# Rescheduling of the modulation GEMV stream, the V projection's token order, weight prefetch, and the tail of the first layer's output projection

A Trainium2 kernel in Tile, reviewed for correctness before it was run.

## The reference

~~~python
import math
import jax, jax.numpy as jnp
from jax import lax
import numpy as np
D_MODEL = 2048
BATCH = 1
SEQ = 512
DEPTH = 2
GRID_W = 64
CTX_LEN = 256
D_MIX = D_MODEL
D_CONV = D_MIX // 4
D_ATTN = D_MIX // 2
D_POOL = D_MIX // 4
N_HEADS = 8
V_DIM = D_ATTN // N_HEADS
QK_DIM = V_DIM // 2
ATTN_SCALE = QK_DIM ** -0.5
Q_BLOCK = 128
CONV_W = 3
POOL_WINDOWS = (2, 4, 8, 16)
N_POOL_GROUPS = 4
POOL_GROUP = D_POOL // N_POOL_GROUPS
ROPE_THETA = 10000.0
LN_EPS = 1e-5
RMS_EPS = 1e-5
DEEPNORM_ALPHA = (2 * DEPTH) ** 0.25
DEEPNORM_BETA = (8 * DEPTH) ** -0.25
SPLIT_SIZES = (D_CONV, D_CONV, D_CONV, D_CONV, D_ATTN, D_ATTN, D_ATTN, D_ATTN, D_POOL, D_POOL)
SPLIT_POINTS = tuple(int(s) for s in np.cumsum(SPLIT_SIZES)[:-1])
D_IN = sum(SPLIT_SIZES)
ATT_K_OFF = 4 * D_CONV + D_ATTN
ATT_V_END = 4 * D_CONV + 3 * D_ATTN
kernel_name = 'hybrid_parallel_heads_dit_block'
def _layernorm(x, g, b):
    xf = x.astype(jnp.float32)
    mu = jnp.mean(xf, axis=-1, keepdims=True)
    var = jnp.mean(jnp.square(xf - mu), axis=-1, keepdims=True)
    return ((xf - mu) * lax.rsqrt(var + LN_EPS) * g + b).astype(x.dtype)
def _qk_heads(t):
    return t.reshape(t.shape[0], t.shape[1], N_HEADS, 2, QK_DIM)
def _v_heads(t):
    return t.reshape(t.shape[0], t.shape[1], N_HEADS, V_DIM)
def _rope_axial(x, rows, cols):
    half = QK_DIM // 2
    n = half // 2
    inv = ROPE_THETA ** (-jnp.arange(n, dtype=jnp.float32) / n)
    def rot(v, pos):
        ang = pos.astype(jnp.float32)[:, None] * inv
        cos = jnp.cos(ang)[None, :, None, None, :]
        sin = jnp.sin(ang)[None, :, None, None, :]
        v1, v2 = v[..., :n], v[..., n:]
        return jnp.concatenate([v1 * cos - v2 * sin, v1 * sin + v2 * cos], axis=-1)
    xf = x.astype(jnp.float32)
    return jnp.concatenate([rot(xf[..., :half], rows), rot(xf[..., half:], cols)], axis=-1).astype(x.dtype)
def _diff_attn(qb, k_all, v_all, lam):
    s = jnp.einsum('bqhid,bkhid->bhiqk', qb.astype(jnp.float32) * ATTN_SCALE, k_all.astype(jnp.float32))
    p = jax.nn.softmax(s, axis=-1)
    a = p[:, :, 0] - lam * p[:, :, 1]
    return jnp.einsum('bhqk,bkhe->bqhe', a.astype(v_all.dtype), v_all)
def _diff_subln(o, g, lam_init):
    of = o.astype(jnp.float32)
    y = of * lax.rsqrt(jnp.mean(jnp.square(of), axis=-1, keepdims=True) + RMS_EPS) * g * (1.0 - lam_init)
    return y.reshape(o.shape[0], o.shape[1], D_ATTN).astype(o.dtype)
def _short_conv(u, b_gate, c_gate, g, w):
    v = c_gate * u
    T = u.shape[1]
    vp = jnp.pad(v, ((0, 0), (1, 1), (0, 0)))
    y = vp[:, :T] * w[0] + vp[:, 1:T + 1] * w[1] + vp[:, 2:] * w[2]
    return jax.nn.silu(g) * (b_gate * y)
def _multiscale_pool(u, g, pool_w_l, pool_scale_l):
    B, T, _ = u.shape
    ug = u.reshape(B, T, N_POOL_GROUPS, POOL_GROUP).astype(jnp.float32)
    csum = jnp.concatenate([jnp.zeros_like(ug[:, :1]), jnp.cumsum(ug, axis=1)], axis=1)
    t = jnp.arange(T)
    diffs = []
    for gi, w in enumerate(POOL_WINDOWS):
        lo = jnp.clip(t - w // 2, 0, T)
        hi = jnp.clip(t + w - w // 2, 0, T)
        mean = (csum[:, hi, gi] - csum[:, lo, gi]) / (hi - lo).astype(jnp.float32)[None, :, None]
        diffs.append(mean - ug[:, :, gi])
    d = jnp.stack(diffs, axis=2).astype(u.dtype)
    y = jnp.einsum('btgc,gcd->btgd', d, pool_w_l).reshape(B, T, D_POOL) * pool_scale_l
    return jax.nn.silu(g) * y
def _mix_output(parts, att, lam_init, conv_w_l, subln_g_l, pool_w_l, pool_scale_l, w_out_l):
    cu, cb, cc, cg, _q, _k, _v, ag, pu, pg = parts
    y_conv = _short_conv(cu, cb, cc, cg, conv_w_l)
    y_attn = jax.nn.silu(ag) * _diff_subln(att, subln_g_l, lam_init)
    y_pool = _multiscale_pool(pu, pg, pool_w_l, pool_scale_l)
    return jnp.concatenate([y_conv, y_attn, y_pool], axis=-1) @ w_out_l
def setup_inputs(seed: int = 0) -> dict:
    key = jax.random.key(seed)
    ks = jax.random.split(key, 18)
    f32 = jnp.float32
    def nrm(k, shape, s):
        return s * jax.random.normal(k, shape, f32)
    return {
        'x': nrm(ks[0], (BATCH, SEQ, D_MODEL), 1.0),
        'c': nrm(ks[1], (BATCH, D_MODEL), 1.0),
        'ctx': nrm(ks[2], (BATCH, CTX_LEN, D_MODEL), 1.0),
        'c_ctx': nrm(ks[3], (D_MODEL,), 1.0),
        'w_mod': nrm(ks[4], (DEPTH, D_MODEL, 3 * D_MODEL), 0.5 * D_MODEL ** -0.5),
        'b_mod': nrm(ks[5], (DEPTH, 3 * D_MODEL), 0.02),
        'w_in': nrm(ks[6], (DEPTH, D_MODEL, D_IN), D_MODEL ** -0.5),
        'conv_w': nrm(ks[7], (DEPTH, CONV_W, D_CONV), CONV_W ** -0.5),
        'lam_q1': nrm(ks[8], (DEPTH, QK_DIM), 0.1),
        'lam_k1': nrm(ks[9], (DEPTH, QK_DIM), 0.1),
        'lam_q2': nrm(ks[10], (DEPTH, QK_DIM), 0.1),
        'lam_k2': nrm(ks[11], (DEPTH, QK_DIM), 0.1),
        'subln_g': 1.0 + nrm(ks[12], (DEPTH, V_DIM), 0.02),
        'pool_w': nrm(ks[13], (DEPTH, N_POOL_GROUPS, POOL_GROUP, POOL_GROUP), POOL_GROUP ** -0.5),
        'pool_scale': 1.0 + nrm(ks[14], (DEPTH, D_POOL), 0.02),
        'w_out': nrm(ks[15], (DEPTH, D_MIX, D_MODEL), DEEPNORM_BETA * D_MIX ** -0.5),
        'ln_g': 1.0 + nrm(ks[16], (DEPTH, D_MODEL), 0.02),
        'ln_b': nrm(ks[17], (DEPTH, D_MODEL), 0.02),
    }
def reference(x, c, ctx, c_ctx, w_mod, b_mod, w_in, conv_w, lam_q1, lam_k1, lam_q2, lam_k2,
              subln_g, pool_w, pool_scale, w_out, ln_g, ln_b):
    B, L, _ = x.shape
    ROWS = L // GRID_W
    rows = jnp.repeat(jnp.arange(ROWS, dtype=jnp.int32), GRID_W)
    cols = jnp.broadcast_to(jnp.arange(GRID_W, dtype=jnp.int32)[None, :], (ROWS, GRID_W)).reshape(-1)
    n_blk = L // Q_BLOCK
    xl, xc = x, ctx
    for l in range(DEPTH):
        last = l == DEPTH - 1
        sh_l, sc_l, g_l = jnp.split(jax.nn.silu(c) @ w_mod[l] + b_mod[l], 3, axis=-1)
        sh_c, sc_c, g_c = jnp.split(jax.nn.silu(c_ctx) @ w_mod[l] + b_mod[l], 3, axis=-1)
        hl = xl * (1.0 + sc_l[:, None, :]) + sh_l[:, None, :]
        hc = xc * (1.0 + sc_c) + sh_c
        lam_init = 0.8 - 0.6 * math.exp(-0.3 * l)
        lam = (jnp.exp(jnp.sum(lam_q1[l].astype(jnp.float32) * lam_k1[l].astype(jnp.float32)))
               - jnp.exp(jnp.sum(lam_q2[l].astype(jnp.float32) * lam_k2[l].astype(jnp.float32)))
               + lam_init)
        parts_l = jnp.split(hl @ w_in[l], SPLIT_POINTS, axis=-1)
        ql = _rope_axial(_qk_heads(parts_l[4]), rows, cols)
        kl = _rope_axial(_qk_heads(parts_l[5]), rows, cols)
        vl = _v_heads(parts_l[6])
        if last:
            kc, vc = jnp.split(hc @ w_in[l][:, ATT_K_OFF:ATT_V_END], 2, axis=-1)
            parts_c = None
        else:
            parts_c = jnp.split(hc @ w_in[l], SPLIT_POINTS, axis=-1)
            kc, vc = parts_c[5], parts_c[6]
        kc = _qk_heads(kc)
        vc = _v_heads(vc)
        k_all = jnp.concatenate([kc, kl], axis=1)
        v_all = jnp.concatenate([vc, vl], axis=1)
        q_blocks = ql.reshape(B, n_blk, Q_BLOCK, N_HEADS, 2, QK_DIM).swapaxes(0, 1)
        att_l = lax.map(lambda qb: _diff_attn(qb, k_all, v_all, lam), q_blocks)
        att_l = att_l.swapaxes(0, 1).reshape(B, L, N_HEADS, V_DIM)
        out_l = _mix_output(parts_l, att_l, lam_init, conv_w[l], subln_g[l], pool_w[l], pool_scale[l], w_out[l])
        xl_new = _layernorm(DEEPNORM_ALPHA * xl + g_l[:, None, :] * out_l, ln_g[l], ln_b[l])
        if not last:
            att_c = _diff_attn(_qk_heads(parts_c[4]), kc, vc, lam)
            out_c = _mix_output(parts_c, att_c, lam_init, conv_w[l], subln_g[l], pool_w[l], pool_scale[l], w_out[l])
            xc = _layernorm(DEEPNORM_ALPHA * xc + g_c * out_c, ln_g[l], ln_b[l])
        xl = xl_new
    return xl
_drawn_inputs = setup_inputs
def setup_inputs(seed=0):
    import zlib
    import numpy as np
    out = dict(_drawn_inputs(seed))
    spreads = {}
    factors = {'ctx': 4.754,
     'b_mod': 6.663,
     'lam_q1': 8.0,
     'lam_k1': 8.0,
     'lam_q2': 8.0,
     'lam_k2': 8.0,
     'subln_g': 53.605,
     'pool_scale': 59.621}
    for name, (base, spread) in spreads.items():
        noise = np.random.default_rng([zlib.crc32(name.encode()), seed]).standard_normal(out[name].shape)
        drawn = base * np.exp(spread * noise) if base else spread * noise
        out[name] = __import__('jax').numpy.asarray(drawn.astype(out[name].dtype))
    for name, factor in factors.items():
        out[name] = (out[name] * factor).astype(out[name].dtype)
    return out
~~~

## The kernel before

This version passed the check below.

Parts that the change does not touch are left out, as marked.

~~~python
import math
from collections import deque
import numpy as np
import concourse.bass as bass
import concourse.tile as tile
from concourse import mybir
from concourse.masks import make_identity
F32 = mybir.dt.float32
F32R = mybir.dt.float32r
BF16 = mybir.dt.bfloat16
AF = mybir.ActivationFunctionType
ALU = mybir.AluOpType
AX = mybir.AxisListType
P = 128
D = 2048
KT = D // P
L = 512
C = 256
T = L + C
NH = 8
ALPHA = 4 ** 0.25
EPS = 1e-5
LAM_INIT = [0.8 - 0.6 * math.exp(-0.3 * l) for l in range(2)]
M_CU, M_CB, M_CC, M_CG, M_Q, M_K, M_AG, M_PU, M_PG = 0, 4, 8, 12, 16, 24, 32, 40, 44
PAIRS = [0, 1, 2, 3, 4, 6, 7, 5]
KCH = 512
NKC = D // KCH
MSPLIT = 24
LAG = 2000
LV, LH0, LG, LH1 = 0, -500, -500, 1000
RH1 = 0.25
RG = 1.0
JB = 5
JD = D - JB * P
class Timed:
    def __init__(self, eng, cost):
        self.eng, self.cost, self.t = eng, cost, 0.0
    def __getattr__(self, name):
        fn = getattr(self.eng, name)
        def timed(*a, **k):
            self.t += self.cost(name, a, k)
            return fn(*a, **k)
        return timed
def free_size(ap):
    n = 1
    for d in ap.shape[1:]:
        n *= d
    return n
def dve_cost(name, a, k):
    if name == "memset":
        return 0.0
    n = free_size(k["in_" if name in ("tensor_reduce", "bn_stats") else "out"])
# ... lines 53 to 57 left out
def body(tc, A, out):
    nc = tc.nc
    V, PE = Timed(nc.vector, dve_cost), Timed(nc.tensor, pe_cost)
    S, G, SP = nc.scalar, nc.gpsimd, nc.sync
    with tc.tile_pool(name="sb", bufs=1) as sb, tc.tile_pool(
        name="ps", bufs=1, space=bass.MemoryType.PSUM
    ) as psp, tc.tile_pool(name="dr", bufs=1, space=bass.MemoryType.DRAM) as dr, tc.manual_schedule():
        def st(shape, name, dt=F32, tag=None, bufs=1):
            return sb.tile(shape, dt, name=name, tag=tag or name, bufs=bufs)
# ... lines 67 to 86 left out
        pw = st([P, P], "pw")
        jk = st([P, KCH], "jk", BF16)
        neglam = st([P, 2], "neglam")
        sc1 = st([P, KT, 2], "sc1")
# ... lines 91 to 101 left out
        lat = [psp.tile([P, 512], F32, name=f"lat{i}") for i in range(2)]
        cps = [psp.tile([P, 512], F32, name=f"cps{i}") for i in range(2)]
        SS = [psp.tile([P, 2, 512], F32, name=f"SS{i}") for i in range(2)]
        vsc = [dr.tile([P, 6, 2, 512], F32R, name=f"vsc{j}") for j in range(2)]
        ysc = dr.tile([KT, P, T], F32, name="ysc")
        gsc = dr.tile([3, D], F32, name="gsc")
        nsc = dr.tile([L, D], F32, name="nsc")
        srow, hrow = (dr.tile([2, D], F32, name=n_) for n_ in ("srow", "hrow"))
# ... lines 110 to 113 left out
        class WStream:
            BUFS, RAW = 4, 5
# ... lines 116 to 122 left out
            def dma(self, n=1):
                while n and len(self.raws) < self.raw and self.nd < len(wseq):
                    r = st([P, 512], f"raw{self.nd}", tag="raw", bufs=self.RAW)
                    SP.dma_start(out=r, in_=wseq[self.nd])
                    self.raws.append(r)
                    self.nd += 1
                    n -= 1
            def _split(self, dst=None):
                if not self.raws:
                    self.dma()
                r = self.raws.popleft()
                if dst is None:
                    h = st([P, 512], f"wh{self.ns}", F32R, tag="wh", bufs=self.BUFS)
                    l = st([P, 512], f"wl{self.ns}", F32R, tag="wl", bufs=self.BUFS)
# ... lines 137 to 142 left out
                return h, l
            def ahead(self):
                while self.ring < self.nf + self.look and self.ns < len(wseq) and self.ns not in extra:
                    self.subs.append(self._split())
                    self.ring += 1
            def get(self):
                self.ahead()
                return self.subs.popleft()
            def side(self, dst):
                assert self.ns in extra
                return self._split(dst)
            def done(self, n=1):
                self.nf += n
        W = WStream()
        att = deque()
        modq = deque()
        def step(q):
            while q:
                try:
                    next(q[0])
                    return True
                except StopIteration:
                    q.popleft()
            return False
        slotn = [0]
        left = [0]
# ... lines 169 to 171 left out
        def later(dt, fn):
            due.setdefault(slotn[0] + dt, []).append(fn)
        def pump(n=1):
            for _ in range(n):
# ... lines 176 to 180 left out
                credit[0] = min(credit[0] + rate[0], 3.0)
                if modq and credit[0] >= 1 and V.t < PE.t - left[0]:
                    credit[0] -= 1
                    step(modq)
# ... lines 185 to 220 left out
        CYC = [[2, 2, 2, 2, 3, 2, 2, 5], [2, 2, 2, 2, 3, 2, 2, 5]]
        def layer_tiles(l):
            i = 0
            r = []
            for h, n in enumerate(CYC[l]):
                o = xs[i:i + n]
                i += n
                r.append([M_Q + h, M_K + h] + (o[:1] + [M_AG + h] + o[1:] if h < NH - 1 else o + [M_AG + h]))
            assert i == len(xs)
            return r
        lt = [layer_tiles(l) for l in range(2)]
        SIDE = [(1, 3), (1, 6)] + [(2, j) for j in range(8)]
        NSIDE = len(SIDE)
        LP = 12
        for l in range(2):
# ... lines 236 to 240 left out
            for ch in range(4):
                so = [2 * p + i for p in PAIRS for i in range(2)]
                if l and ch == 3:
                    so = so[NSIDE:]
                for n_, k_ in enumerate(so):
                    wseq.append(A["wo"][l, ch, k_])
                    if l and n_ % 2 and (ch, n_ // 2) in SIDE:
                        extra.add(len(wseq))
                        i = SIDE.index((ch, n_ // 2))
                        wseq.append(A["wo"][l, 3, 2 * PAIRS[i // 2] + i % 2])
        accs = [lat[0], lat[1], SS[0][:, 0], SS[0][:, 1], SS[1][:, 0], SS[1][:, 1]]
        ready = [[0], [1], [], [2, 3], [], [4, 5]]
# ... lines 253 to 256 left out
        def mm3(o, hi, lo, rhi, rlo, first, last):
            PE.matmul(o, lhsT=hi, rhs=rhi, start=first, stop=False)
            PE.matmul(o, lhsT=hi, rhs=rlo, start=False, stop=False)
            PE.matmul(o, lhsT=lo, rhs=rhi, start=False, stop=last)
        def tokmm(slots, subs, toks, first, last):
            for t in toks:
                for i, (s, w) in enumerate(zip(slots, subs)):
                    hi, lo = stat(s, t)
                    mm3(accs[t], hi, lo, w[0], w[1], first and i == 0, last and i == len(subs) - 1)
        NB = 4
        def mod_load(n):
            w, (p_, k) = wb[n % NB], divmod(n, KT)
            SP.dma_start(out=w[:, 0:JB * P].rearrange("p (j c) -> p j c", c=P), in_=A["wm0a"][p_, k])
            SP.dma_start(out=w[:, JB * P:D], in_=A["wm0b"][p_, k])
            SP.dma_start(out=cv[:, n % 3, 0:T], in_=A["xT"][k])
        def mod_mm(n):
            for j in range(JB):
# ... lines 274 to 279 left out
        def mod_sum(n):
            p_, k = divmod(n, KT)
            a = (sh if p_ else sc1)[:, k]
            V.scalar_tensor_tensor(out=a, in0=cps[n % 2][:, 0:2], scalar=0.5, in1=a, op0=ALU.mult, op1=ALU.add)
        def to_rows(cols, rows):
            for i, r in enumerate((bst.rearrange("p a b c -> p (a b c)"), acc.rearrange("p a b -> p (a b)"))):
                ps = cps[i][0:16, 2:2 + P]
                PE.transpose(ps, cols[:, :, i], ident)
                S.copy(out=r[0:16, 0:P], in_=ps)
                G.dma_start(out=rows[i].rearrange("(t p) -> t p", p=P), in_=r[0:16, 0:P])
        lats = [lat[0], lat[1], SS[0][:, 0], SS[0][:, 1]]
        ctxs = [SS[1][:, i // 2, (i % 2) * C:(i % 2) * C + C] for i in range(4)]
        rawt = [pp[:, i] for i in range(3)] + [raw4]
        def startup():
            SP.dma_start(out=scol, in_=A["ct"])
            one = cs[0:1, 1, 0:P]
            row1 = wb[3][0:1, 0:JD]
            SP.dma_start(out=row1, in_=A["crow"][1:2, JB * P:])
            SP.dma_start(out=srows[0], in_=A["crow"][0:1, JB * P:].to_broadcast([P, JD]))
            for n in range(3):
                mod_load(n)
                W.dma()
            V.tensor_scalar(out=b1, in0=bm[:, 16:32], scalar1=1.0, scalar2=None, op0=ALU.add)
            V.memset(one, 1.0)
            silu2_into(scol, hA)
            silu2_into(srows[0], pp.rearrange("p a b -> p (a b)")[:, 0:JD])
            for j in range(0, JD, 512):
                e = min(j + 512, JD)
                dst, ps = srows[1][:, j:e], accs[j // 512][:, 0:e - j]
                PE.matmul(ps, lhsT=one, rhs=row1[:, j:e], start=True, stop=True)
                S.activation(out=dst, in_=ps, func=AF.Tanh, scale=0.5)
                V.scalar_tensor_tensor(out=dst, in0=dst, scalar=1.0, in1=ps, op0=ALU.add, op1=ALU.mult)
# ... lines 312 to 316 left out
            for n in range(2 * KT):
# ... lines 318 to 334 left out
                if n == KT:
                    for i in range(4):
                        S.copy(out=rawt[i][:, 0:L], in_=lats[i])
                    for i in range(4):
                        S.copy(out=rawt[i][:, L:T], in_=ctxs[i])
                w = W.get()
                if n + 3 < 2 * KT:
                    mod_load(n + 3)
# ... lines 343 to 345 left out
                if p_:
                    for t in range(6):
                        tokmm([k], [w], [t], k == 0, k == KT - 1)
                        for i in ready[t] if k == KT - 1 else ():
                            e0(i)
                else:
                    for i in range(4):
                        c = slice(i * P, i * P + P)
                        mm3(lats[i], w[0][:, c], w[1][:, c], hhl[k], hll[k], k == 0, k == KT - 1)
                    for i in range(4):
                        c = slice(i * P, i * P + P)
                        mm3(ctxs[i], w[0][:, c], w[1][:, c], hhc[k], hlc[k], k == 0 and i % 2 == 0, k == KT - 1 and i % 2 == 1)
                W.done()
                if n == 1:
                    lambdas()
                if n == 2 * KT - 4:
                    W.raw = W.RAW
                    W.look = W.BUFS
            to_rows(sh, hrow)
        bv = mv.rearrange("p a b -> p (a b)")[:, 0:8].rearrange("p (a b) -> p a b", b=2)
        conv_left = [4]
        def conv_first():
            def tile(i):
                for j, (a, b) in enumerate(((0, L), (L, T))):
                    S.activation(out=rawt[i][:, a:b], in_=rawt[i][:, a:b], func=AF.Identity, bias=bv[:, i, j:j + 1], scale=1.0)
            def ev(i):
                ev_x(0, first4[i], rawt[i][:, 0:L], rawt[i][:, L:T])
                conv_left[0] -= 1
            for d, fn, i in ((1, tile, 0), (2, ev, 0), (2, tile, 1), (3, ev, 1), (4, tile, 2), (5, tile, 3), (8, ev, 2), (9, ev, 3)):
                later(d, lambda fn=fn, i=i: fn(i))
            later(11, lambda: alloc_o(0))
            yield
        def mod_gen(tiles, nv, kcs, buf, rows=None):
            sbm, rawm, jk = buf
            wts, dst, scale = (A["wmbg"], acc, 0.5) if rows is None else (A["wxt"], bv, 1.0)
            first = (lambda t: bm[:, 32 + t:33 + t]) if rows is None else (lambda t: 0.0)
            rows = srow if rows is None else rows
            items = [(kc, t) for kc in kcs for t in tiles]
            def load(i):
                SP.dma_start(out=rawm[i % 2], in_=wts[items[i][0], items[i][1]])
            for i in range(2):
                load(i)
            i = 0
            for kc in kcs:
                SP.dma_start(out=sbm[:, 0:nv], in_=rows.rearrange("(o a) b -> o a b", o=1)[:, 0:nv, kc * KCH:(kc + 1) * KCH].to_broadcast([P, nv, KCH]))
                for _ in range(3):
                    yield
                for t in tiles:
                    for j in range(nv):
                        a = dst[:, t, j:j + 1]
                        V.tensor_tensor_reduce(out=jk[j], in0=rawm[i % 2], in1=sbm[:, j], scale=scale,
                                               scalar=first(t) if kc == 0 else a,
                                               op0=ALU.mult, op1=ALU.add, accum_out=a)
                        if j == nv - 1 and i + 2 < len(items):
                            load(i + 2)
                        yield
                    i += 1
        def mod_buf(l):
            m5 = st([P, 2048], f"m5_{l}", tag="z5")
            return (m5[:, 0:1024].rearrange("p (a b) -> p a b", a=2), [m5[:, 1024:1536], m5[:, 1536:2048]], Z["jk"])
        def mod_buf2():
            f = cv.rearrange("p a b -> p (a b)")
            return (f[:, 0:1024].rearrange("p (a b) -> p a b", a=2), [f[:, 1024:1536], f[:, 1536:2048]],
                    [pp[:, j, 512:768].bitcast(BF16) for j in range(2)])
        class Cvt:
            def __init__(self):
                self.free = deque([0, 1, 2])
                self.held = []
            def take(self):
                i = self.free.popleft()
                self.held.append(i)
                return i
            def give(self, i):
                self.held.remove(i)
                self.free.append(i)
        cvt = Cvt()
        Z = {}
        lo_, hi_ = slice(0, 64), slice(64, 128)
        def alloc_head_tiles(l):
# ... lines 425 to 433 left out
            K = Z["K"]
            Z["Kl"] = [(K[:, 2, 0:512], K[:, 2, 512:T]), (q[:, 2 * T:2 * T + 512], v[:, 14 * P:16 * P])]
            G.memset(rq, 0.0)
            for part, rows in zip(Z["Kl"], (hi_, lo_)):
                for x, c in zip(part, (slice(0, 512), slice(512, T))):
                    S.copy(out=x[rows], in_=rq[rows, c])
        def alloc_o(l):
            Z["o"] = st([P, 3, T], f"o_{l}", tag="z4")
        def v_evac(l, ch):
            def flat(x):
                return x.rearrange("p a b -> p (a b)")
            stg = [Z["vf"][:, 0:1024], Z["Qf"][:, 0:1024], flat(Z["K"])[:, 0:1024]]
            stg += [flat(Z["a"].rearrange("p a b c -> p (a b) c"))[:, 1024 * j:1024 * j + 1024] for j in range(3)]
            def ev(t):
                x = stg[t]
                S.copy(out=x[:, 0:512], in_=accs[t])
                V.tensor_sub(out=x[:, 512:1024], in0=accs[t], in1=x[:, 0:512].bitcast(F32))
                SP.dma_start(out=vsc[ch][:, t].rearrange("p s e -> p (s e)").bitcast(F32), in_=x.bitcast(F32))
            return ev
        def v_phase(l, ch, pre=None):
            ev = v_evac(l, ch)
            for j in range(8):
                w = [W.get(), W.get()]
                if pre:
                    pre(j)
                for n, t in enumerate(range(6) if j else (0, 1, 4, 5, 2, 3)):
                    tokmm([2 * j, 2 * j + 1], w, [t], j == 0, j == 7)
                    pump()
                    if j == 7:
                        for i in ready[t]:
                            ev(i)
                W.done(2)
        lb = [0]
        ssn = [0]
        sbusy = [False, False]
        def next_S():
            ssn[0] += 1
            assert not sbusy[ssn[0] % 2]
            sbusy[ssn[0] % 2] = True
            return SS[ssn[0] % 2]
        def free_S(s):
            i = [x is s for x in SS].index(True)
            assert sbusy[i]
            sbusy[i] = False
        scores_left = [0]
        sag = [-1]
        tail = [0]
        def attention(l, h):
            Q, K, a, v, o = Z["Q"], Z["K"], Z["a"], Z["v"], Z["o"]
            for j in range(2):
                G.dma_start(out=v[:, j], in_=vsc[h // 4][:, :, j, (h % 4) * P:(h % 4 + 1) * P])
            assert not conv_left[0]
            nu = 2 if l else 3
            ntok = nu * 256
            acts = {}
            def at(t, fn):
                acts.setdefault(t, []).append(fn)
            def score(t, qt, i):
                box = {}
# ... lines 493 to 496 left out
                def mm():
# ... lines 498 to 505 left out
                    for ap, kh, kl in parts:
                        PE.matmul(ap, lhsT=Q[:, i, qs], rhs=kh, start=True, stop=False)
                        PE.matmul(ap, lhsT=Q[:, i, qs], rhs=kl, start=False, stop=True)
                    scores_left[0] -= 1
                def ex():
                    sv = box["s"]
                    V.tensor_reduce(out=sm[:, i:i + 1], in_=sv, axis=AX.X, op=ALU.max, negate=True)
                    S.activation(out=po, in_=sv, func=AF.Exp,
                                 bias=sm[:, i:i + 1], scale=1.0, accum_out=sm[:, 2 + i:3 + i])
                    free_S(box["t"])
                def norm():
                    p0 = pp[:, qt % 2, 0:w]
                    V.reciprocal(out=sm[:, 4:6], in_=sm[:, 2:4])
                    V.tensor_mul(out=sm[:, 5:6], in0=sm[:, 5:6], in1=neglam[:, l:l + 1])
                    V.tensor_scalar(out=p0, in0=p0, scalar1=sm[:, 4:5], scalar2=None, op0=ALU.mult)
                    V.scalar_tensor_tensor(out=p0, in0=po, scalar=sm[:, 5:6], in1=p0, op0=ALU.mult, op1=ALU.add)
                at(t, mm)
# ... lines 523 to 546 left out
            def pvmm(t, u):
# ... lines 548 to 551 left out
                def mm():
                    pv = box["p"] = cps[(lb[0] + 1) % 2][:, 256:512]
                    for j, kt in enumerate(kts):
                        mm3(pv, v[:, 0, kt], v[:, 1, kt], a[:, 0, kt], a[:, 1, kt], j == 0, j == n - 1)
                def ev():
                    S.copy(out=o[:, 0, c], in_=box["p"])
                    S.activation(out=o[:, 1, c], in_=box["p"], func=AF.Square)
                at(t, mm)
                at(t + dv, ev)
            nq = 2 * nu
            scores_left[0] = 2 * nq
            t, gs, gt, gp, dx, dn, dc, dl, dv, ge, gf = PAR[l]
            for qt in range(nq):
                score(t, qt, 0)
                t += gs
                if qt >= 3 and qt % 2:
                    pvmm(t, qt // 2 - 1)
                    t += gp
# ... lines 570 to 585 left out
            w = ntok // 2
            s = next_S() if h < NH - 1 or l else None
            ps = [s[:, j] if s is not None else cps[j] for j in range(2)]
            for j in range(2):
                PE.matmul(ps[j][:, 0:w], lhsT=ones, rhs=o[:, 1, j * w:j * w + w], start=True, stop=True)
            yield
            for j in range(2):
                S.activation(out=o[:, 1, j * w:j * w + w], in_=ps[j][:, 0:w], func=AF.Sqrt, bias=epsc, scale=1.0)
            if s is not None:
                free_S(s)
            yield
# ... lines 597 to 606 left out
        PAR = [(10, 3, 4, 2, 2, 4, 2, 3, 2, 2, 6), (7, 3, 2, 0, 1, 2, 1, 2, 1, 2, 3)]
        def mtile(l, m, ctx, hook=None):
            lb[0] += 1
            pl = lat[lb[0] % 2]
# ... lines 611 to 651 left out
        def ev_q(l, h, pl, pc):
            ctx = l == 0
            n = T if ctx else L
            Q = Z["Q"]
# ... lines 656 to 668 left out
        def ev_k(l, h, pl, pc):
            K = Z["K"]
# ... lines 671 to 687 left out
        def ev_x(l, m, pl, pc):
            ctx = l == 0
            n = T if ctx else L
            if m < 16:
# ... lines 692 to 698 left out
                elif kind == 0:
# ... lines 700 to 704 left out
                    for ps, a, b in segs(pl, pc, ctx):
                        o = base[a]
                        V.tensor_mul(out=v[:, o:o + b - a], in0=c[:, a:b], in1=ps)
                    def taps(js, done):
                        for j in js:
                            for ps, a, b in segs(pl, pc, ctx):
# ... lines 711 to 737 left out
            elif m >= M_PU and m < M_PG:
# ... lines 739 to 779 left out
                def fin():
                    dst = st_["nxt"]
                    for ps, a, b in segs(pl, pc, ctx):
                        PE.matmul(ps, lhsT=pw, rhs=dst[:, off[a]:off[a] + b - a], start=True, stop=True)
                    ng = l * 4 + g + 1
                    if ng < 8:
# ... lines 786 to 836 left out
        def h_affine():
            for i in range(2):
                V.tensor_scalar(out=hA[:, :, i], in0=acc[:, 32:48, i], scalar1=1.0, scalar2=None, op0=ALU.add)
                V.tensor_mul(out=hB[:, :, i], in0=hA[:, :, i], in1=lnc[:, 1])
                V.tensor_add(out=hB[:, :, i], in0=hB[:, :, i], in1=acc[:, 16:32, i])
# ... lines 842 to 848 left out
        cur = [0]
        def ln_stat(t):
            V.bn_aggr(out=mv[:, t], in_=bst[:, t].rearrange("p a b -> p (a b)"))
            r, m = rst[:, t:t + 1], nmr[:, t:t + 1]
            S.activation(out=r, in_=mv[:, t, 1:2], func=AF.Sqrt, bias=epsc, scale=1.0)
            V.reciprocal(out=r, in_=r)
            V.scalar_tensor_tensor(out=m, in0=mv[:, t, 0:1], scalar=-1.0, in1=r, op0=ALU.mult, op1=ALU.mult)
        def ln_half(z, t, i, eng):
            r, m, c = rst[:, t:t + 1], nmr[:, t:t + 1], z[t][:, i * 1024:i * 1024 + 1024]
            if eng is V:
# ... lines 859 to 861 left out
        def h_step(z, k, which):
            toks = range(4) if which == 0 else (4, 5)
            n = L if which == 0 else C
            ps = cps[k % 2]
            for i, t in enumerate(toks):
                PE.transpose(ps[:, i * P:(i + 1) * P], z[t][:, k * P:(k + 1) * P], ident)
            hf = pp[:, k % 3, 0:n]
# ... lines 869 to 875 left out
            V.tensor_sub(out=hl, in0=hf, in1=hh.bitcast(F32))
        def h_all(z, ev):
            rest = {3: lambda: ev(4), 5: lambda: ev(5), 7: lambda: (ln_stat(4), ln_stat(5))}
            for n, (t, i) in enumerate(((4, 0), (4, 1), (5, 0), (5, 1))):
                rest[9 + 2 * n] = lambda t=t, i=i: ln_half(z, t, i, V if i else S)
            for k in range(KT):
                h_step(z, k, 0)
                if k in rest:
                    rest[k]()
                yield
            for k in range(KT):
                h_step(z, k, 1)
                yield
        hq = deque()
        def gemm2(l):
            ctx = l == 0
            ntk = 6 if ctx else 4
            z = {}
            src = A["xn"] if l == 0 else nsc
            if l:
                accs[2:4] = cps
            rdy = ready if ctx else [[t] for t in range(4)]
            for ch in range(4):
                if ctx and ch == 1:
                    mb = mod_buf2()
                    modq.append(mod_gen(range(MSPLIT, 48), 2, (2,), mb))
                    modq.append(mod_gen(range(16, 48), 2, (3,), mb))
                cc = slice(ch * 512, ch * 512 + 512)
                gB, gC, gD = cs[:, 0], cs[:, 1], rq[:, 0:512]
                def zload(t, cc=cc):
                    if t not in z:
                        assert t < 4 or not att
                        z[t] = st([P, D], f"z{l}_{t}", tag=f"z{t}")
                    G.dma_start(out=z[t][:, cc], in_=src[t * P:(t + 1) * P, cc])
                def gload(cc=cc):
                    G.dma_start(out=gB, in_=gsc[2 * l:2 * l + 1, cc].to_broadcast([P, 512]))
                    if ctx:
                        G.dma_start(out=gC, in_=gsc[1:2, cc].to_broadcast([P, 512]))
                    else:
                        G.dma_start(out=gC, in_=A["ln_g"][0:1, cc].to_broadcast([P, 512]))
                        G.dma_start(out=gD, in_=A["ln_b"][0:1, cc].to_broadcast([P, 512]))
                def prep(t, cc=cc):
                    zp = z[t][:, cc]
                    V.tensor_mul(out=zp, in0=zp, in1=gC)
                    V.tensor_add(out=zp, in0=zp, in1=gD)
                def ev(t, ch=ch, cc=cc, stats=True):
                    zp = z[t][:, cc]
                    xp = pp[:, t % 3, 0:512]
                    V.tensor_mul(out=xp, in0=accs[t], in1=gB if t < 4 or l else gC)
                    V.scalar_tensor_tensor(out=zp, in0=zp, scalar=ALPHA, in1=xp, op0=ALU.mult, op1=ALU.add)
                    if stats:
                        bn(t, ch, zp)
                def bn(t, ch, zp):
                    V.bn_stats(out=bst[:, t, ch, :], in_=zp)
                last = ch == 3
                first = NSIDE if l and last else 0
                npair = (KT - first) // 2 if not last or l else 6
                zl = [[], [0], [1], [2], [3], [4, 5], [], []] if npair > 4 else [[0, 1], [2, 3], []]
                for j in range(npair):
                    w = [W.get(), W.get()]
                    if l and (ch, j) in SIDE:
                        i = len(side)
                        if i == 0:
                            more = st([P, 2, 2, 512], "more", F32R, tag="cv")
                        if i < 2:
                            dst = (more[:, i, 0], more[:, i, 1])
                        else:
                            dst = tuple(x[:, 2 * i - 4:2 * i - 2, :].rearrange("p a b -> p (a b)") for x in hca)
                        side.append(W.side(dst))
                    if ch == 0:
                        for s in range(3, 7) if j == 0 else (2 * j + 5, 2 * j + 6):
                            if s < KT:
                                y_dma(s, ctx)
                    if j == (1 if npair > 4 else 0):
                        gload()
                    for t in zl[j]:
                        if t < ntk:
                            zload(t)
                            if l:
                                later(LP if ch == 0 else 4, lambda t=t: prep(t))
                    for t in range(ntk):
                        tokmm(range(first + 2 * j, first + 2 * j + 2), w, [t], j == 0, not last and j == 7)
                        for i in rdy[t] if not last and j == 7 else ():
                            ev(i, stats=False)
                            later(3 + i, lambda t=i, ch=ch, zp=z[i][:, cc]: bn(t, ch, zp))
                        if ch == 0:
                            pump()
                            if t in (1, 2) and 2 <= 2 * j + 1 + t < KT and (j or t == 2):
                                y_split(2 * j + 1 + t, ctx)
                        elif ctx or t % 2:
                            pump()
                    W.done(2)
                    if ch == 0:
                        pump()
            flush()
            S.activation(out=rst[:, 0:1], in_=epsc, func=AF.Sqrt)
            if ctx:
                assert not modq
                h_affine()
                w = [W.get() for _ in range(4)]
                for t in range(5):
                    tokmm([12, 13, 14, 15], w, [t], False, True)
                    for i in rdy[t]:
                        ev(i)
                        ln_stat(i)
                        ln_half(z, i, 0, S)
                        ln_half(z, i, 1, V if i == 3 else S)
                        G.dma_start(out=nsc[i * P:(i + 1) * P, :], in_=z[i])
                hq.append(h_all(z, ev))
                for i in range(4):
                    tokmm([12 + i], [w[i]], [5], False, i == 3)
                    W.done()
                    W.ahead()
                    if i >= 2:
                        step(hq)
            else:
                fg = st([P, D], "fg", tag="z4")
                fb = st([P, D], "fb", tag="z5")
                G.dma_start(out=fg, in_=A["ln_g"][1:2, :].to_broadcast([P, D]))
                G.dma_start(out=fb, in_=A["ln_b"][1:2, :].to_broadcast([P, D]))
                hv = [slice(i * 1024, i * 1024 + 1024) for i in range(2)]
                for t in range(4):
                    tokmm(range(NSIDE), side, [t], False, True)
                    ev(t)
                    V.bn_aggr(out=mv[:, t], in_=bst[:, t].rearrange("p a b -> p (a b)"))
                    r = rst[:, t:t + 1]
                    S.activation(out=r, in_=mv[:, t, 1:2], func=AF.Sqrt, bias=epsc, scale=1.0)
                    own = hv[:1] if t < 2 else hv
                    for c in own:
                        V.scalar_tensor_tensor(out=z[t][:, c], in0=z[t][:, c], scalar=mv[:, t, 0:1], in1=fg[:, c],
                                               op0=ALU.subtract, op1=ALU.mult)
                    V.reciprocal(out=r, in_=r)
                    if t < 2:
                        c, m = hv[1], nmr[:, t:t + 1]
                        V.scalar_tensor_tensor(out=m, in0=mv[:, t, 0:1], scalar=-1.0, in1=r, op0=ALU.mult, op1=ALU.mult)
                        S.activation(out=z[t][:, c], in_=z[t][:, c], func=AF.Identity, scale=r, bias=m)
                        G.tensor_mul(out=z[t][:, c], in0=z[t][:, c], in1=fg[:, c])
                        G.tensor_add(out=z[t][:, c], in0=z[t][:, c], in1=fb[:, c])
                    for c in own:
                        V.scalar_tensor_tensor(out=z[t][:, c], in0=z[t][:, c], scalar=r, in1=fb[:, c], op0=ALU.mult, op1=ALU.add)
                    for c in hv:
                        SP.dma_start(out=out[t * P:(t + 1) * P, c], in_=z[t][:, c])
        side = []
        for l in range(2):
            ctx = l == 0
            cur[0] = l
            if l == 0:
                startup()
                mb = mod_buf(0)
                modq.append(mod_gen(range(4), 2, range(NKC), mb, hrow))
                modq.append(conv_first())
                modq.append(mod_gen(range(0, 16), 2, range(NKC), mb))
                modq.append(gate_row(0, 0, 0))
                modq.append(gate_row(0, 1, 1))
                modq.append(mod_gen(range(16, 48), 2, range(2), mb))
                modq.append(mod_gen(range(16, MSPLIT), 2, (2,), mb))
            else:
                for k in range(KT):
                    step(hq)
                    wh, wl = W.get()
                    for i in range(4):
                        c = slice(i * P, i * P + P)
                        mm3(lats[i], wh[:, c], wl[:, c], hhl[k], hll[k], k == 0, k == KT - 1)
                    W.done()
                ev_x(1, M_CC, lats[0], None)
                ev_x(1, M_CU, lats[1], None)
                flush()
                ev_x(1, M_CB, lats[2], None)
                ev_x(1, M_CG, lats[3], None)
                alloc_head_tiles(1)
                def more(j):
                    step(hq)
                    step(hq)
                v_phase(1, 0, more)
# ... lines 1050 to 1058 left out
            else:
                G.dma_start(out=pw, in_=A["pool_w"][0, 0])
            for i, n_ in enumerate(("cos", "sin")):
                G.dma_start(out=cs[:, i], in_=A[n_])
            if l:
                modq.append(mod_gen(range(48, 64), 1, range(NKC), mod_buf(1)))
                modq.append(gate_row(48, 0, 2))
            for c in lt[l]:
                for m in c:
                    isk = M_K <= m < M_AG
                    mtile(l, m, ctx or isk, ylh if m == lt[l][-1][-1] else None)
            while tail[0] < NH:
                step(att)
            tail[0] = 0
            while step(modq):
                pass
            flush()
# ... lines 1076 to 1078 left out
def _layout(i):
# ... lines 1080 to 1093 left out
    bg = np.concatenate([wm[0][:, 2 * D:], wm[1]], 1)
    r["wmbg"] = ca(bg.reshape(NKC, KCH, 64, P).transpose(0, 2, 3, 1))
    r["bm"] = ca(f("b_mod").reshape(96, P).T)
    wi = f("w_in")
    na = np.concatenate([wi[:, :, :4096], wi[:, :, 5120:]], 2)
    r["wa"] = ca(na.reshape(2, 4, 4, P, 48, P).transpose(0, 4, 1, 3, 2, 5)).reshape(2, 48, 4, P, 512)
    r["wx"] = ca(na.reshape(2, KT, P, 12, 4, P)[:, :, :, [2, 0, 1, 3], 0]).reshape(2, KT, P, 512)
    r["wxt"] = ca(r["wx"][0].reshape(NKC, KCH, 4, P).transpose(0, 2, 3, 1))
    r["wv"] = ca(wi[:, :, 4096:5120].reshape(2, KT, P, 2, 512).transpose(0, 3, 1, 2, 4))
    r["wo"] = ca(f("w_out").reshape(2, KT, P, 4, 512).transpose(0, 3, 1, 2, 4))
# ... lines 1104 to 1115 left out
    d = p % 64
    pos = np.where((d // 32 == 0)[:, None], (t // 64)[None], (t % 64)[None]).astype(np.float32)
    ang = pos * inv[d % 16][:, None]
    r["cos"] = np.cos(ang).astype(np.float32)
    r["sin"] = (np.sin(ang) * np.where(d % 32 < 16, -1.0, 1.0)[:, None]).astype(np.float32)
    e = np.zeros((4, 16), np.float32)
    for gi in range(4):
# ... lines 1123 to 1129 left out
def kernel(**inputs):
    import concourse.bacc as _bacc
    from concourse.bass_utils import run_bass_kernel_spmd as _run
    nc = _bacc.Bacc("TRN2", target_bir_lowering=False, num_devices=1)
    lay = _layout(inputs)
    arrays, aps = {}, {}
    for name, a in lay.items():
        arrays[f"in_{name}_dram"] = a
        aps[name] = nc.dram_tensor(f"in_{name}_dram", a.shape, mybir.dt.from_np(a.dtype), kind="ExternalInput").ap()
    o = nc.dram_tensor("out_0_dram", (L, D), F32, kind="ExternalOutput").ap()
# ... lines 1140 to 1144 left out
~~~

## The change

The change removes stalls without altering the arithmetic. It moves four modulation tiles of chunk 2 from the output projection into the earlier head phase, loads each broadcast row with its own DMA, and gives those loads more pump slots to land. The V projection keeps its special first-pass token order only where the second layer needs it, and the weight stream splits ahead again right after each side weight. At the end of the first layer's output projection, tokens 2 and 3 finish first so that their layer norm overlaps the matmuls of tokens 0 and 1.

~~~diff
--- before.py
+++ after.py
@@ -24,9 +24,9 @@
 M_CU, M_CB, M_CC, M_CG, M_Q, M_K, M_AG, M_PU, M_PG = 0, 4, 8, 12, 16, 24, 32, 40, 44
 PAIRS = [0, 1, 2, 3, 4, 6, 7, 5]
 KCH = 512
 NKC = D // KCH
-MSPLIT = 24
+MSPLIT = 28
 LAG = 2000
 LV, LH0, LG, LH1 = 0, -500, -500, 1000
 RH1 = 0.25
 RG = 1.0
@@ -374,9 +374,9 @@
             for d, fn, i in ((1, tile, 0), (2, ev, 0), (2, tile, 1), (3, ev, 1), (4, tile, 2), (5, tile, 3), (8, ev, 2), (9, ev, 3)):
                 later(d, lambda fn=fn, i=i: fn(i))
             later(11, lambda: alloc_o(0))
             yield
-        def mod_gen(tiles, nv, kcs, buf, rows=None):
+        def mod_gen(tiles, nv, kcs, buf, rows=None, gap=3):
             sbm, rawm, jk = buf
             wts, dst, scale = (A["wmbg"], acc, 0.5) if rows is None else (A["wxt"], bv, 1.0)
             first = (lambda t: bm[:, 32 + t:33 + t]) if rows is None else (lambda t: 0.0)
             rows = srow if rows is None else rows
@@ -386,10 +386,11 @@
             for i in range(2):
                 load(i)
             i = 0
             for kc in kcs:
-                SP.dma_start(out=sbm[:, 0:nv], in_=rows.rearrange("(o a) b -> o a b", o=1)[:, 0:nv, kc * KCH:(kc + 1) * KCH].to_broadcast([P, nv, KCH]))
-                for _ in range(3):
+                for j in range(nv):
+                    SP.dma_start(out=sbm[:, j], in_=rows[j:j + 1, kc * KCH:(kc + 1) * KCH].to_broadcast([P, KCH]))
+                for _ in range(gap):
                     yield
                 for t in tiles:
                     for j in range(nv):
                         a = dst[:, t, j:j + 1]
@@ -455,9 +456,9 @@
             for j in range(8):
                 w = [W.get(), W.get()]
                 if pre:
                     pre(j)
-                for n, t in enumerate(range(6) if j else (0, 1, 4, 5, 2, 3)):
+                for t in (0, 1, 4, 5, 2, 3) if pre and not j else range(6):
                     tokmm([2 * j, 2 * j + 1], w, [t], j == 0, j == 7)
                     pump()
                     if j == 7:
                         for i in ready[t]:
@@ -897,10 +898,10 @@
             rdy = ready if ctx else [[t] for t in range(4)]
             for ch in range(4):
                 if ctx and ch == 1:
                     mb = mod_buf2()
-                    modq.append(mod_gen(range(MSPLIT, 48), 2, (2,), mb))
-                    modq.append(mod_gen(range(16, 48), 2, (3,), mb))
+                    modq.append(mod_gen(range(MSPLIT, 48), 2, (2,), mb, gap=5))
+                    modq.append(mod_gen(range(16, 48), 2, (3,), mb, gap=5))
                 cc = slice(ch * 512, ch * 512 + 512)
                 gB, gC, gD = cs[:, 0], cs[:, 1], rq[:, 0:512]
                 def zload(t, cc=cc):
                     if t not in z:
@@ -941,8 +942,9 @@
                             dst = (more[:, i, 0], more[:, i, 1])
                         else:
                             dst = tuple(x[:, 2 * i - 4:2 * i - 2, :].rearrange("p a b -> p (a b)") for x in hca)
                         side.append(W.side(dst))
+                        W.ahead()
                     if ch == 0:
                         for s in range(3, 7) if j == 0 else (2 * j + 5, 2 * j + 6):
                             if s < KT:
                                 y_dma(s, ctx)
@@ -970,18 +972,25 @@
             flush()
             S.activation(out=rst[:, 0:1], in_=epsc, func=AF.Sqrt)
             if ctx:
                 assert not modq
+                w = [W.get() for _ in range(4)]
+                def done(i):
+                    ev(i)
+                    ln_stat(i)
+                    ln_half(z, i, 0, S)
+                    ln_half(z, i, 1, V if i == 1 else S)
+                    G.dma_start(out=nsc[i * P:(i + 1) * P, :], in_=z[i])
+                for c in range(2):
+                    for t in (2, 3):
+                        tokmm(range(12 + 2 * c, 14 + 2 * c), w[2 * c:2 * c + 2], [t], False, c == 1)
+                done(2)
+                done(3)
+                for t in (0, 1):
+                    tokmm([12, 13, 14, 15], w, [t], False, True)
+                    done(t)
                 h_affine()
-                w = [W.get() for _ in range(4)]
-                for t in range(5):
-                    tokmm([12, 13, 14, 15], w, [t], False, True)
-                    for i in rdy[t]:
-                        ev(i)
-                        ln_stat(i)
-                        ln_half(z, i, 0, S)
-                        ln_half(z, i, 1, V if i == 3 else S)
-                        G.dma_start(out=nsc[i * P:(i + 1) * P, :], in_=z[i])
+                tokmm([12, 13, 14, 15], w, [4], False, True)
                 hq.append(h_all(z, ev))
                 for i in range(4):
                     tokmm([12 + i], [w[i]], [5], False, i == 3)
                     W.done()
@@ -1021,9 +1030,9 @@
             cur[0] = l
             if l == 0:
                 startup()
                 mb = mod_buf(0)
-                modq.append(mod_gen(range(4), 2, range(NKC), mb, hrow))
+                modq.append(mod_gen(range(4), 2, range(NKC), mb, hrow, gap=5))
                 modq.append(conv_first())
                 modq.append(mod_gen(range(0, 16), 2, range(NKC), mb))
                 modq.append(gate_row(0, 0, 0))
                 modq.append(gate_row(0, 1, 1))
~~~

## The check

The check is the build for the chip, then a run in the instruction-level simulator with its race detector on. The run must end, and the outputs must be finite and agree with the reference within bounds. The ways it can end:

A. it passes
B. a data race: two accesses to the same memory (SBUF, PSUM or DRAM) that nothing orders, a PSUM bank conflict among them
C. a semaphore race: a wait that different increments can meet, or an increment or clear that is not ordered with a wait and can change what the wait sees
D. deadlock or hang: instructions wait on each other for ever, whether the build finds the cycle, the simulator stops, or the run times out
E. NaN or inf turns up in an output or on the way
F. wrong values: finite, but they differ from the reference by more than the check allows
G. a read of memory that was never written or still holds another tile's data, or an access out of bounds
H. the build refuses the kernel: no space, an operand or instruction that the hardware rules do not allow, or a check of the builder such as low-precision accumulation
I. the chip stops the program with an error

## The review, before the run

**Output-projection tail (largest rewrite).** In chunk 3 of layer 0, `npair` is 6, so slots 0 to 11 are accumulated with no stop.
- The new code gives tokens 2 and 3 slots 12–13 with `w[0:2]` and stop False, then slots 14–15 with `w[2:4]` and stop on `c == 1`. Each token gets every slot once, in the old order.
- Tokens 0, 1 and 4 get `[12, 13, 14, 15]`, and token 5 keeps its loop.
- Interleaving the open groups of tokens 2 and 3 is harmless. They are `SS[0][:, 0]` and `SS[0][:, 1]`, each a full 2 KiB bank. The Trainium skill's PSUM page confines a first-matmul clear to its own bank, and no start is issued here anyway.
- `done(2)` and `done(3)` come after both groups stop.
- `ev` uses `pp[:, t % 3]`, so tokens 3 and 0 share a buffer. These are ordinary tracked accesses in program order.
- `h_affine` now follows the norms, but the visible parts of `ln_half` and `ln_stat` do not use `hA` or `hB`. Their consumer appears to be `h_step`, whose generator is queued afterwards.
- Tokens 4 and 5 are still evacuated in `h_all`.

**Weight ring.** Four `W.get()` calls need `ring` to reach `nf + 4`, which `look = BUFS = 4` allows; all earlier pairs are done.
- `W.ahead()` after `W.side` keeps the limit `ring < nf + look`. With pair j unreleased it can split only the next two tiles, into slots already marked done.
- Side weights take an explicit `dst`, so they use no ring slot.
- The loop stops at `self.ns not in extra`, so the next `side` assertion still finds its index.

**Modulation coverage.** Tiles 16–47 receive chunks 0 and 1 early. Chunk 2 runs for 16–27 early and 28–47 late, and chunk 3 runs late. Each accumulates once, and `first(t)` is used only at `kc == 0`.

**`assert not modq`.** The late generators took 51 + 67 = 118 steps. They now take 45 + 69 = 114, plus one call to retire the last.
- Chunks 1 to 3 offer 48 + 48 + 36 = 132 pumps.
- The `V.t` gate sees the same cumulative modulation work by the end, since eight operations moved earlier. The demand on pump slots falls.
- The early generators are drained by `while step(modq)`.

**Row DMAs.** `sbm[:, j]` is [128, 512] and `rows[j:j+1, ...]` broadcasts to the same shape, as the `gsc` loads do. For `nv = 1` only row 0 is read. Each Vector reduce reads the `sbm[:, j]` its DMA filled, and the next chunk's overwrite follows those reads in program order on a tracked tile. The Trainium skill's DMA page requires waiting on completion rather than on queue order; Tile emits that wait. For these row loads `gap` sets timing only.

**V order.** The conditional yields (0, 1, 4, 5, 2, 3) only for `pre` and j == 0. Pass 7 stays `range(6)`, so `ready[3]` and `ready[5]` still fire after both halves. The dropped `n` was unused. Layer 1's first V pass keeps the order that lets `lats[2]` and `lats[3]` drain.

**Least trusted place: `gap=5` on the `hrow` generator.** It grows from 4×(3+8) = 44 to 4×(5+8) = 52 steps.
- If startup performs the first V half, as its `e0` calls suggest, one V phase gives 48 pumps, so the generator now ends inside the first head tiles.
- `conv_first` then needs 9 more slots for `conv_left` and 11 for `alloc_o`, around slot 64 at one step per pump.
- Attention head 0 needs Q and K projected first, but pumps per `mtile` are not shown, so the margin is not known.
- The risks are `assert not conv_left[0]`, an exhausted `cvt`, or a missing `Z["o"]`, all caught at build. A silent clobber of `pp` is less likely.

**Numerics.** Each accumulation keeps its order and precision; only the engine normalising some halves changes.

Chances: A 82%, B 3%, C 1%, D 2%, E 1%, F 3%, G 2%, H 5%, I 1%.

Forecast: A.

## The result

The version passed the check. It also gave the right result on a Trainium2 chip.

## Which parts matter

Each of these was run through the same check:

- the change without its part at lines 28 to 28 (from `MSPLIT = 24`) of the kernel before: was refused by the build ("AssertionError:  /   line 1150, in kernel: body(tc, aps, o) /   line 1087, in body: gemm2(l)")
- the change without its part at lines 390 to 459 (from `SP.dma_start(out=sbm[:, 0:nv], in_=rows.rearrange("(o a) b -> o a b", `) of the kernel before: passed the check
- the change without its part at lines 974 to 1025 (from `h_affine()`) of the kernel before: passed the check

## Why

**The queue that must be empty before the tail.** The run that decides is the one with `MSPLIT = 24` put back. It was refused with an `AssertionError` under `gemm2(l)`. The printed frames stop there, so the failing line is not shown. The counts point to `assert not modq`, for the following reasons.

Each late `mod_gen` yields `gap` times per chunk and then once per tile and vector. The late demand in the versions that were run is:
- Kernel before: (3 + 24·2) + (3 + 32·2) = 51 + 67 = 118 steps. It passed.
- Change with `MSPLIT = 24`: 53 + 69 = 122. It was refused.
- Change in full: (5 + 20·2) + 69 = 45 + 69 = 114. It passed. The change without lines 974 to 1025 has the same late count, and it passed too.
- Change without lines 390 to 459: `range(3)` is back, so `gap` has no effect, giving 43 + 67 = 110. It passed.

One further call retires the last generator. In these runs the outcome follows the count. If the queue assertion is the one that fired, the limit lies between 118 and 122.

Chunks 1 to 3 of layer 0 give 48 + 48 + 36 = 132 pumps, more than 123. Under this reading the raw number of pumps is therefore not the limit. A pump steps the queue only when `credit[0] >= 1 and V.t < PE.t - left[0]`, so a pump can pass without a step. The code that sets `rate` and `left` is partly left out, so the refused slots cannot be counted here.

On this reading, raising `gap` to 5 without the new `MSPLIT` overruns the schedule. Moving four tiles of chunk 2 earlier removes eight steps and pays for it. The early share does not count against that assertion, because `while step(modq)` drains it before layer 0's `gemm2`. Tiles 16–47 still receive each chunk once, as both ranges use the same `MSPLIT`. Changing only one of the two ranges would drop or repeat a contribution and give wrong values (not run).

**The rewritten tail.** Slots 0 to 11 were accumulated without a stop. Tokens 2 and 3 then take slots 12–13 and 14–15, with stop only on `c == 1`, and tokens 0, 1 and 4 take all four. `first` is False throughout, so no start flag discards the earlier sum. Passing True would lose slots 0–11 for that token (not run). Tokens 2 and 3 use separate banks of `SS[0]`, and both groups stop before `done(2)`. The four weights stay held until `W.done()` in token 5's loop. Putting back the old tail, and in the same run the `hrow` generator's old gap, also passed, so correctness does not hang on this order.

**Row loads and V order.** `sbm[:, j]` receives the same 512 columns of row `j` as before, only by its own DMA. Pass 7 still runs `range(6)`, so `ready` fires after both halves of each pair. The version without this part passed too.

**Weight ring.** `ahead` goes on only while `self.ring < self.nf + self.look` and `self.ns not in extra` both hold. The added call therefore neither takes a held slot nor splits a side weight into the ring.

**Not settled.** The innermost assertion line of the refused build, how many pumps the gate refuses, and how much margin the 114 steps have.

## On a chip

The result states that this version also gave the right answer on a Trainium2 chip, so correctness there does not rest on the simulator alone. The number of chip runs and the speed are not shown.

## The review in hindsight

The forecast was right. The step that decided it was counting the late generators against the version that had passed: "They now take 45 + 69 = 114" against "51 + 67 = 118", with the demand falling. The run with the old `MSPLIT` bears out that this comparison was the right test.

The review's doubt did not go to the part that the runs found tight. It named "`gap=5` on the `hrow` generator" as the least trusted place and did not ask what the same `gap=5` costs in the late queue without the new `MSPLIT`. That sum, 53 + 69 = 122 against the proven 118, would have shown that the wider gap without the new `MSPLIT` exceeds the count known to pass, and so that `assert not modq` is a check to watch.

The figure of 132 pumps also reads as a comfortable bound. If that assertion is the one that fired, as the counts suggest, 122 steps and one retiring call did not fit. The comparison with the older count, together with the note that the `V.t` gate sees the same cumulative work, carried the weight.

The checks of the tail and the row loads agree with the pass of the full version. The runs that left those parts out passed too, so they neither confirm nor refute those checks.

## What to carry to other kernels

When background work is fed one step at a time into a foreground loop and must be finished by an assertion, count its steps before and after the change, with idle yields counted as full steps. Where a gate can refuse a slot, the number of slots is only an upper bound; compare with a count that is known to pass, and check what the change does to the gate's own inputs. When one edit adds steps and another removes them, work out each alone, since one may pass only together with the other.
